# A change to a kernel

A Trainium2 kernel in Tile for eight cores. Each change is traced through the code before it is run; then its result is given, and at the end why.

## The inputs

From the reference program:

~~~python
D_MODEL = 1024
BATCH = 1
SEQ = 256
DEPTH = 2
HEAD_DIM = 64
MOBA_HEADS = D_MODEL // (2 * HEAD_DIM)
NSA_HEADS = D_MODEL // (2 * HEAD_DIM)
NSA_KV_GROUPS = 2
NSA_HPG = NSA_HEADS // NSA_KV_GROUPS
MOBA_BLOCK = 256
MOBA_TOPK = 3
CMP_LEN = 32
CMP_STRIDE = 16
SLC_BLOCK = 64
SLC_TOPN = 16
WINDOW = 512
Q_CHUNK = 128
RMS_EPS = 1e-6
NEG = -1e9
FORCE_BONUS = 1e4
MOBA_W = MOBA_HEADS * HEAD_DIM
NSA_W = NSA_HEADS * HEAD_DIM
KV_W = NSA_KV_GROUPS * HEAD_DIM
SPLITS = [MOBA_W] * 4 + [NSA_W] + [KV_W] * 6 + [3 * NSA_HEADS] + [NSA_W]
D_IN = sum(SPLITS)
kernel_name = "hybrid_moba_nsa_sandwich_adaln"
_drawn_inputs = setup_float32
def setup_float32(seed: int = 0) -> dict:
    key = jax.random.key(0)
    ks = jax.random.split(key, 16)
    L, D, dh = DEPTH, D_MODEL, HEAD_DIM
    nrm = lambda k, shape, s: jax.random.normal(k, shape, jnp.float32) * s
    return {
        "x": nrm(ks[0], (BATCH, SEQ, D), 1.0),
        "c": nrm(ks[1], (BATCH, D), 1.0),
        "w_ada": nrm(ks[2], (L, D, 3 * D), D ** -0.5),
        "b_ada": nrm(ks[3], (L, 3 * D), 0.01),
        "g_pre": 1.0 + nrm(ks[4], (L, D), 0.1),
        "g_post": 1.0 + nrm(ks[5], (L, D), 0.1),
        "w_in": nrm(ks[6], (L, D, D_IN), D ** -0.5),
        "w_out": nrm(ks[7], (L, D, D), D ** -0.5),
        "pe_k": nrm(ks[8], (L, CMP_LEN, dh), 0.1),
        "pe_v": nrm(ks[9], (L, CMP_LEN, dh), 0.1),
        "w_ck1": nrm(ks[10], (L, CMP_LEN * dh, dh), (CMP_LEN * dh) ** -0.5),
        "w_ck2": nrm(ks[11], (L, dh, dh), dh ** -0.5),
        "w_cv1": nrm(ks[12], (L, CMP_LEN * dh, dh), (CMP_LEN * dh) ** -0.5),
        "w_cv2": nrm(ks[13], (L, dh, dh), dh ** -0.5),
    }
def setup_float32(seed=0):
    import zlib
    import numpy as np
    out = dict(_drawn_inputs(seed))
    spreads = {}
    factors = {'b_ada': 3.149, 'pe_k': 8.0}
    for name, (base, spread) in spreads.items():
        noise = np.random.default_rng([zlib.crc32(name.encode()), seed]).standard_normal(out[name].shape)
        drawn = base * np.exp(spread * noise) if base else spread * noise
        out[name] = __import__('jax').numpy.asarray(drawn.astype(out[name].dtype))
    for name, factor in factors.items():
        out[name] = (out[name] * factor).astype(out[name].dtype)
    return out
def setup_inputs():
    return {k: jnp.asarray(v).astype(jnp.bfloat16) for k, v in setup_float32(0).items()}
~~~

## The kernel

This version passes the check below. Parts that the changes do not touch are left out, as marked.

~~~python
import numpy as np
import ml_dtypes
from concourse import mybir, bass
BF = mybir.dt.bfloat16
F32 = mybir.dt.float32
ACT = mybir.ActivationFunctionType
OP = mybir.AluOpType
AX = mybir.AxisListType
NEG = -float(2 ** 30)
EPS = 1e-6
C_B = 0
C_BT = 384
C_BC = 768
C_BCT = 800
# ... lines 15 to 19 left out
TBW = 1196
# ... lines 21 to 25 left out
def _tables():
# ... lines 27 to 30 left out
    tb = np.zeros((8, 128, TBW), np.float32)
    pos = np.arange(256)
    for c in range(8):
        sl = 2.0 ** (-(c + 1))
        t = tb[c]
        q0, q1 = pos[:128], pos[128:]
        def bias(q, k):
            return np.where(q[:, None] >= k[None, :], sl * k[None, :], NEG)
        t[:, 0:128] = bias(q0, q0)
        t[:, 128:384] = bias(q1, pos)
        t[:, 384:512] = bias(q0, q0).T
        t[:, 512:640] = bias(q1, q0).T
        t[:, 640:768] = bias(q1, q1).T
        kp = 16 * np.arange(15) + 31
        cb = np.full((256, 16), NEG)
        cb[:, :15] = np.where(pos[:, None] >= kp[None, :], sl * kp[None, :], NEG)
        cb[:31, 15] = 0.0
        t[:, C_BC:C_BC + 16] = cb[:128]
        t[:, C_BC + 16:C_BC + 32] = cb[128:]
        t[0:16, C_BCT:C_BCT + 256] = cb.T
# ... lines 51 to 57 left out
            for i in range(4):
                t[32 * l + 4 * c + i, C_PE + 4 * l + i] = 1.0
        for u in range(32):
            tok = 32 * c + u
            t[tok % 128, C_X + 32 * (tok // 128) + u] = 1.0
    return ta.astype(ml_dtypes.bfloat16), tb.astype(ml_dtypes.bfloat16)
def kernel(tc, ins, outs):
    nc = tc.nc
    ta_np, tb_np = _tables()
    ta_d = nc.inline_tensor(ta_np, name="tab_a")
    tb_d = nc.inline_tensor(tb_np, name="tab_b")
    pid = nc.sync.partition_id()
    V, S, P, G = nc.vector, nc.scalar, nc.tensor, nc.gpsimd
    SYNC = mybir.DependencyInfo(mybir.DependencyClass.Sync, mybir.DependencyReason.DATA)
    def nm_of(i):
        return (getattr(i, "ins", None) or i).name
    def gate(dma, after):
        tc.add_manual_dep(getattr(dma, "ins", None) or dma, nm_of(after), SYNC, reason="pace the loads")
    with tc.sbuf_pool(name="sbuf", bufs=1) as sb, tc.psum_pool(name="ps", bufs=1) as pp, tc.manual_schedule():
        def T(shape, dt, name):
            return sb.tile(shape, dt, name=name)
        def PS(name):
            return pp.tile([128, 512], F32, name="bank" + name)
        def PSB(name):
            return pp.tile([128, 512], F32, name="bank" + name)[:].bitcast(BF)
        ct = T([128, 8], BF, "ct")
        tabA = T([128, 256], BF, "tabA")
        tabB = T([128, TBW], BF, "tabB")
        wada = [T([128, 8, 384], BF, f"wada{l}") for l in range(2)]
        xr = T([128, 2, 1024], BF, "xr")
        rows = T([38, 128], BF, "rows")
        rowp = T([64, 128], BF, "rowp")
        WKV = [T([128, 8, 128], BF, f"wkv{l}") for l in range(2)]
        WQ = [T([128, 8, 128], BF, f"wq{l}") for l in range(2)]
        WV = [T([128, 8, 128], BF, f"wv{l}") for l in range(2)]
        WZ = [T([128, 8, 128], BF, f"wz{l}") for l in range(2)]
        WC1 = [T([64, 2, 4, 64], BF, f"wc1{l}") for l in range(2)]
        WC2 = [T([128, 64], BF, f"wc2{l}") for l in range(2)]
        WO = [T([128, 8, 1024], BF, f"wo{l}") for l in range(2)]
        gates = {}
        D = nc.sync.dma_start
        D(out=ct[:], in_=ins["c"][0].rearrange("(p k) -> p k", p=128))
        D(out=xr[:], in_=ins["x"][0].rearrange("(a p) f -> p a f", p=128))
        D(out=wada[0][:], in_=ins["w_ada"][0].rearrange("(p k) c -> p k c", p=128))
        A = nc.scalar.dma_start
        A(out=tabA[:], in_=ta_d[:, :])
        A(out=rows[32:38, :], in_=ins["b_ada"].rearrange("l (k p) -> (l k) p", p=128))
        A(out=rows[0:16, :], in_=ins["g_pre"].rearrange("l (k p) -> (l k) p", p=128))
        A(out=rows[16:32, :], in_=ins["g_post"].rearrange("l (k p) -> (l k) p", p=128))
        def ld_pe():
            D(out=rowp[:, 0:64], in_=ins["pe_k"].rearrange("l i d -> (l i) d"))
            D(out=rowp[:, 64:128], in_=ins["pe_v"].rearrange("l i d -> (l i) d"))
        def seg(l, dst, base, width, k0=0, k1=8):
            wi = ins["w_in"][l].rearrange("(k p) c -> p k c", p=128)
            return D(out=dst[:, k0:k1, :], in_=wi[:, k0:k1, bass.ds(pid * width + base, width)])
        def ld_kv(l, hh):
            return seg(l, WKV[l], 2560, 128, 4 * hh, 4 * hh + 4)
        def ld_qk(l):
            return seg(l, WQ[l][:, :, 0:64], 0, 64), seg(l, WQ[l][:, :, 64:128], 512, 64)
        def ld_vq(l):
            return seg(l, WV[l][:, :, 0:64], 1024, 64), seg(l, WV[l][:, :, 64:128], 2048, 64)
        def ld_z(l):
            return seg(l, WZ[l][:, :, 0:64], 1536, 64), seg(l, WZ[l][:, :, 64:128], 3352, 64)
        def ld_c(l):
            r = []
            for v, nm in enumerate(("w_ck1", "w_cv1")):
                src = ins[nm][l, bass.ds(pid * 256, 256), :].rearrange("(i d) e -> d i e", d=64)
                r.append(D(out=WC1[l][:, v, :, :], in_=src))
            r.append(D(out=WC2[l][0:64, :], in_=ins["w_ck2"][l]))
            r.append(D(out=WC2[l][64:128, :], in_=ins["w_cv2"][l]))
            return r
        def ld_o(l, i):
            r = []
            for hh in range(2):
                src = ins["w_out"][l, 512 * hh + 256 * i:512 * hh + 256 * i + 256, :].rearrange("(k p) c -> p k c", p=64)
                r.append(D(out=WO[l][64 * hh:64 * hh + 64, 4 * i:4 * i + 4, :], in_=src))
            return r
        def ld_tab():
            return D(out=tabB[:], in_=tb_d[bass.ds(pid, 1), :, :].rearrange("a p f -> p (a f)"))
        ones = T([128, 512], BF, "ones")
# ... lines 138 to 146 stand in the diff
        kcm = [T([128, 16], BF, f"kcm{l}") for l in range(2)]
        for l in range(2):
            G.memset(Vm[l][:, :, 64], 2.0)
            G.memset(Vn[l][:, :, 64], 4.0)
            G.memset(Vc[l][:], 0.0)
            G.memset(Vc[l][:, 64:65], 4.0)
            G.memset(kcm[l][:], 0.0)
        idb = tabA[:, 0:128]
        idf = T([128, 128], F32, "idf")
        btf = T([128, 128], F32, "btf")
        gm = T([128, 1], F32, "gm")
        mod_l = [T([128, 3], F32, f"modl{l}") for l in range(2)]
        mod_e = [T([128, 8, 3], F32, f"mode{l}") for l in range(2)]
        kc_l = [T([64, 8, 120], BF, f"kcl{l}") for l in range(2)]
        kc_e = [T([64, 8, 120], BF, f"kce{l}") for l in range(2)]
        kv_l = [T([128, 256], BF, f"kvl{l}") for l in range(2)]
        kv_e = [T([128, 8, 256], BF, f"kve{l}") for l in range(2)]
        hid_l = [T([128, 8, 15], BF, f"hidl{l}") for l in range(2)]
        hid_e = [T([128, 8, 15], BF, f"hide{l}") for l in range(2)]
        yT_l = [T([128, 8, 32], BF, f"ytl{l}") for l in range(2)]
        yT_e = [T([128, 8, 32], BF, f"yte{l}") for l in range(2)]
        hT0 = T([128, 8, 256], BF, "hT0")
        h_l = T([128, 8, 32], BF, "hl")
        h_e = T([128, 8, 8, 32], BF, "he")
        xo_l = T([128, 256], BF, "xol")
        xo_e = T([128, 8, 256], BF, "xoe")
        def warm(n):
            if n:
                w = PS("H")
# ... lines 176 to 182 stand in the diff
                n = cc.remote_dma_broadcast_einops(dst, src, remote_sem=sem, repeat=pat)
                cc.wait_inc(sem, n, acquire=[dst])
            def a2a(dst, src, pat="R p S f -> S p R f"):
                sem = sems.pop(0)
                n = cc.remote_dma_broadcast_einops(dst, src, remote_sem=sem, rearrange=pat)
                cc.wait_inc(sem, n, acquire=[dst])
            ld_kv(0, 0)
            ld_kv(0, 1)
            warm(9)
            cs = T([128, 8], BF, "cs")
            cth = T([128, 8], F32, "cth")
            S.activation(cth[:], ct[:], ACT.Tanh, scale=0.5)
            V.scalar_tensor_tensor(cth[:], cth[:], 1.0, ct[:], OP.add, OP.mult)
            V.tensor_scalar(cs[:], cth[:], 0.5, None, OP.mult)
            G.tensor_copy(idf[:], tabA[:, 0:128])
            G.tensor_scalar(btf[:], tabA[:, 128:256], 1.0 / 1024, None, OP.mult)
            rT = T([128, 38], F32, "rT")
            rTb = T([64, 16], BF, "rTb")
            a_t = [T([128, 8], F32, f"a{l}") for l in range(2)]
            s_t = [T([128, 8], F32, f"s{l}") for l in range(2)]
# ... lines 203 to 208 stand in the diff
                    for k in range(8):
# ... lines 210 to 216 stand in the diff
                V.tensor_copy(s_t[l][:], e[:, 0:8])
            def mod_gb(l):
                e = mod_e[l][:].rearrange("p r m -> p (r m)")
                G.tensor_tensor(gc[l][:], e[:, 16:24], rT[:, 16 + 8 * l:24 + 8 * l], OP.mult)
                G.tensor_copy(gb[l][:], gc[l][:].rearrange("p (j h) -> p h j", h=2).unsqueeze(3).to_broadcast([128, 2, 4, 32]))
            def mod_gg(l, bank):
                ps = PS(bank)
# ... lines 224 to 232 stand in the diff
            ss0 = T([128, 2], F32, "ss0")
            S.activation(junk[:], xr[:, 1, :], ACT.Square, accum_out=ss0[:, 1:2])
            V.scalar_tensor_tensor(junk1[:], xr[:, 0, :], 1.0, xr[:, 0, :], OP.mult, OP.mult, accum_out=ss0[:, 0:1])
            r0v = T([128, 2], F32, "r0v")
# ... lines 237 to 267 stand in the diff
                    for k in range(8):
                        mm = P.matmul(ps[p0:p0 + hi - lo, 0:256], W[:, k, lo:hi], hT[k], start=(k == 0), stop=(k == 7))
                    return mm
                ps_kv = PS("A")
                gates[f"kvm{l}"] = proj(ps_kv, WKV[l], 0, 128)
                gates[f"kv{l}"] = S.copy(kv_l[l][:], ps_kv[:, 0:256])
# ... lines 274 to 282 stand in the diff
                if l == 0:
                    gate(ld_c(0)[0], gates["kvm0"])
                    ld_pe()
                    ld_z(0)
                ps_q, ps_k = PS("B"), PS("C")
                for k in range(8):
                    P.matmul(ps_q[0:64, 0:256], WQ[l][:, k, 0:64], hT[k], start=(k == 0), stop=(k == 7))
                    P.matmul(ps_k[64:128, 0:256], WQ[l][:, k, 64:128], hT[k], start=(k == 0), stop=(k == 7))
                Qm = T([64, 256], BF, f"qm{l}")
                Km = T([64, 256], BF, f"km{l}")
                Qn = T([128, 256], BF, f"qn{l}")
                vmT = T([64, 256], BF, f"vmt{l}")
                V.tensor_scalar(Qm[:], ps_q[0:64, 0:256], 0.125, None, OP.mult)
                S.copy(Km[:], ps_k[64:128, 0:256])
# ... lines 297 to 304 stand in the diff
                    P.matmul(s[:, 0:128], Q[:, 0:128], K[:, 0:128], start=False, stop=False, skip_group_check=True)
                    P.matmul(s[:, 128:384], Q[:, 128:256], K[:, 0:256], start=False, stop=True, skip_group_check=True)
                    return s
                def st_max(s, nm):
                    mx = T([128, 2], F32, f"mx{nm}{l}")
                    V.reduce_max(mx[:, 0:1], s[:, 0:128], AX.X, negate=True)
                    V.reduce_max(mx[:, 1:2], s[:, 128:384], AX.X, negate=True)
                    return mx
                def st_dg(mx, nm):
                    dg = T([128, 2, 128], BF, f"dg{nm}{l}")
                    for tt in range(2):
                        V.tensor_scalar(dg[:, tt, :], idb, mx[:, tt:tt + 1], None, OP.mult)
                    return dg
                def st_T(b, Q, K):
                    st = PS(b)
                    P.matmul(st[:, 0:384], idb, tabB[:, C_BT:C_BT + 384], start=True, stop=False, skip_group_check=True)
                    P.matmul(st[:, 0:256], K[:, 0:128], Q[:, 0:256], start=False, stop=False, skip_group_check=True)
                    P.matmul(st[:, 256:384], K[:, 128:256], Q[:, 128:256], start=False, stop=False, skip_group_check=True)
                    return st
                def st_D(st, dg):
                    P.matmul(st[:, 0:256], ones[:, 0:128], dg[:].rearrange("p a b -> p (a b)"), start=False, stop=False, skip_group_check=True)
                    P.matmul(st[:, 256:384], ones[:, 0:128], dg[:, 1, :], start=False, stop=True, skip_group_check=True)
                def st_exp(st, nm):
                    pt = T([128, 384], BF, f"pt{nm}{l}")
                    S.activation(pt[:], st[:, 0:384], ACT.Exp)
                    return pt
                def st_PV(b, pt, v0, v1):
                    o = PS(b)
                    P.matmul(o[:, 0:65], pt[:, 0:128], v0, start=True, stop=True)
                    P.matmul(o[:, 65:130], pt[:, 128:256], v0, start=True, stop=False)
                    P.matmul(o[:, 65:130], pt[:, 256:384], v1, start=False, stop=True)
                    return o[:, 0:130].rearrange("p (t f) -> p t f", t=2)
                def st_rec(o, nm, g=None):
                    rc = T([128, 2], F32, f"rc{nm}{l}")
                    V.reciprocal(rc[:], o[:, :, 64])
                    if g is not None:
# ... lines 341 to 355 stand in the diff
                        P.matmul(ps[0:64, 8 * v:8 * v + 8], rowp[:, 64 * v:64 * v + 64], tabB[0:64, C_PE:C_PE + 8], start=True, stop=True)
                    V.tensor_copy(rTb[:], ps[0:64, 0:16])
                hb = T([128, 1], F32, f"hb{l}")
                ps = PS("A")
# ... lines 360 to 383 stand in the diff
                    D(out=wada[1][:, 4:8, :], in_=wa1[:, 4:8, :])
                    for i in range(2):
# ... lines 386 to 404 stand in the diff
                        P.matmul(ps_g[:, 128 * b + 64 * tt:128 * b + 64 * tt + 64], kv[:, 3 + 2 * b, 128 * tt:128 * tt + 128], tabB[:, C_SEL:C_SEL + 64], start=True, stop=True)
                for tt in range(2):
                    P.matmul(ps_g[:, 256 + 3 * tt:259 + 3 * tt], kv[0:24, 6, 128 * tt:128 * tt + 128], tabB[0:24, C_SELG:C_SELG + 3], start=True, stop=True)
                gt = T([128, 2, 3], F32, f"gt{l}")
                Kn = [kv[:, 2, :], kv[:, 4, :]]
                s_0 = st_S("G", Qn, Kn[0])
                mx_0 = st_max(s_0, "n0")
                dg_0 = st_dg(mx_0, "n0")
# ... lines 413 to 429 stand in the diff
                            P.matmul(ps[32 * j:32 * j + 32, 0:256], tabB[:, C_X + 32 * tt:C_X + 32 * tt + 32], xr[:, tt, 256 * j:256 * j + 256], start=(tt == 0), stop=(tt == 1))
# ... lines 431 to 545 stand in the diff
~~~

## The check

Each version is built for the chip and then run in the instruction-level simulator with its race detector on. The run must end, and the outputs must be finite and agree with the reference within bounds. A version can fail by a data race, a semaphore race, a deadlock, NaN or inf, wrong values, a read of memory that it has not written, or a refusal by the build. The simulator fills memory that was never written with NaN and refuses most reads of bytes that still belong to an earlier tile. Tile gives a tile its slot at its first write; tiles of one tag take their slots in the order in which the code first writes them, while other ready work may be reordered; a deadlock over slots is found when the kernel is built.

## Change 1, to the kernel above

~~~diff
--- before.py
+++ after.py
@@ -138,9 +138,10 @@
         V.memset(ones[:], 1.0)
         mhalf = T([128, 2], F32, "mhalf")
         G.memset(mhalf[:], -0.5)
-        epsr = T([128, 3], F32, "epsr")
+        epsr = T([128, 4], F32, "epsr")
         G.memset(epsr[:], 0.0)
         G.memset(epsr[:, 0:1], EPS)
+        G.memset(epsr[:, 3:4], EPS)
         Vm = [T([128, 2, 65], BF, f"vm{l}") for l in range(2)]
         Vn = [T([128, 4, 65], BF, f"vn{l}") for l in range(2)]
         Vc = [T([16, 65], BF, f"vc{l}") for l in range(2)]
@@ -176,7 +177,8 @@
                 for _ in range(n):
                     P.matmul(w[:, 0:512], ones[:, 0:128], ones[:], start=True, stop=True)
         shared = [t[:] for t in (*mod_e, *kc_e, *kv_e, *hid_e, *yT_e, h_e, xo_e)]
-        with tc.collective(replica_groups=[list(range(8))], shared_outs=shared, sems=len(shared)) as cc:
+        nsem = len(shared) + 1
+        with tc.collective(replica_groups=[list(range(8))], shared_outs=shared, sems=nsem) as cc:
             sems = list(cc.sems)
             def ag(dst, src, pat="R p f -> S p R f"):
                 sem = sems.pop(0)
@@ -203,6 +205,7 @@
             gg = [T([128, 256], F32, f"gg{l}") for l in range(2)]
             gc = [T([128, 8], F32, f"gc{l}") for l in range(2)]
             gb = [T([128, 2, 4, 32], F32, f"gb{l}") for l in range(2)]
+            mod_ps = {}
             def mod_mm(l, bank):
                 ps = PS(bank)
                 for m in range(3):
@@ -210,7 +213,9 @@
                         mm = P.matmul(ps[:, m:m + 1], wada[l][:, k, 128 * m:128 * m + 128], cs[:, k:k + 1], start=(k == 0), stop=(k == 7))
                         if m == 2 and k == 0:
                             gates[f"mm{l}"] = mm
-                return V.tensor_tensor(mod_l[l][:], ps[:, 0:3], rT[:, 32 + 3 * l:35 + 3 * l], OP.add)
+                mod_ps[l] = ps
+            def mod_add(l):
+                V.tensor_tensor(mod_l[l][:], mod_ps[l][:, 0:3], rT[:, 32 + 3 * l:35 + 3 * l], OP.add)
             def mod_as(l):
                 e = mod_e[l][:].rearrange("p r m -> p (r m)")
                 V.scalar_tensor_tensor(a_t[l][:], e[:, 8:16], 1.0, rT[:, 8 * l:8 * l + 8], OP.add, OP.mult)
@@ -224,9 +229,6 @@
                 for hh in range(2):
                     P.matmul(ps[:, 128 * hh:128 * hh + 128], gb[l][:, hh, :, :].rearrange("p j t -> p (j t)"), idf[:], start=True, stop=True)
                 S.copy(gg[l][:], ps[:, 0:256])
-            ps_r = PSB("F")
-            P.transpose(ps_r[:, 0:38], rows[:], idb[0:38, 0:38])
-            V.tensor_copy(rT[:], ps_r[:, 0:38])
             junk = T([128, 1024], BF, "junk")
             junk1 = T([128, 1024], BF, "junk1")
             junk2 = T([128, 256], F32, "junk2")
@@ -237,31 +239,38 @@
             r0 = T([128, 2], F32, "r0")
             V.tensor_scalar(r0v[:], ss0[:], 1.0 / 1024, EPS, OP.mult, OP.add)
             G.tensor_tensor(r0[:], r0v[:], mhalf[:], OP.pow)
-            warm(5)
-            gates["mod0"] = mod_mm(0, "A")
-            ag(mod_e[0][:], mod_l[0][:])
             xn = T([128, 2, 1024], BF, "xn")
             for tt in range(2):
                 V.tensor_scalar(xn[:, tt, :], xr[:, tt, :], r0[:, tt:tt + 1], None, OP.mult)
+            warm(5)
+            mod_mm(0, "A")
+            ps_r = PSB("B")
+            P.transpose(ps_r[:, 0:38], rows[:], idb[0:38, 0:38])
+            V.tensor_copy(rT[:], ps_r[:, 0:38])
+            mod_add(0)
+            ag(mod_e[0][:], mod_l[0][:])
             gate(ld_qk(0)[0], gates["mm0"])
             seg(0, WV[0][:, :, 64:128], 2048, 64)
             seg(0, WV[0][:, :, 0:64], 1024, 64)
             ld_tab()
-            tb = [PSB("F"), PSB("E")]
+            tb = [PSB("F"), PSB("E"), PSB("G")]
+            where = [(0, 0), (1, 0), (0, 1), (1, 1), (0, 2), (2, 0), (0, 3), (1, 2)]
             for k in range(8):
-                for tt in range(2):
-                    o = 256 * (k // 2) + 128 * tt
-                    P.transpose(tb[k % 2][:, o:o + 128], xn[:, tt, 128 * k:128 * k + 128], idb)
+                bk, o = where[k]
+                for tt in range(2):
+                    P.transpose(tb[bk][:, 256 * o + 128 * tt:256 * o + 128 * tt + 128], xn[:, tt, 128 * k:128 * k + 128], idb)
+            warm(3)
             mod_as(0)
             for k in range(8):
-                o = 256 * (k // 2)
-                if k % 2 == 0:
-                    V.tensor_scalar(hT0[:, k, :], tb[0][:, o:o + 256], a_t[0][:, k:k + 1], s_t[0][:, k:k + 1], OP.mult, OP.add)
+                bk, o = where[k]
+                if bk != 1:
+                    V.tensor_scalar(hT0[:, k, :], tb[bk][:, 256 * o:256 * o + 256], a_t[0][:, k:k + 1], s_t[0][:, k:k + 1], OP.mult, OP.add)
                 else:
-                    S.activation(hT0[:, k, :], tb[1][:, o:o + 256], ACT.Identity, bias=s_t[0][:, k:k + 1], scale=a_t[0][:, k:k + 1])
+                    S.activation(hT0[:, k, :], tb[bk][:, 256 * o:256 * o + 256], ACT.Identity, bias=s_t[0][:, k:k + 1], scale=a_t[0][:, k:k + 1])
             S.copy(gm[:], tabB[:, C_GM:C_GM + 1])
             xcur = T([128, 256], F32, "xcur0")
-            s0e = T([128, 1], F32, "s0e")
+            h4_ = [T([128, 4, 15], F32, f"h4{l}") for l in range(2)]
+            junk3 = T([128, 256], F32, "junk3")
             for l in range(2):
                 hT = [(hT0[:, k, :] if l == 0 else h_e[:, :, k, :]) for k in range(8)]
                 def proj(ps, W, lo, hi, p0=0):
@@ -274,9 +283,8 @@
                 kvi = kv_l[l][:].rearrange("p (i s j) -> p s i j", s=4, j=4)
                 for g in range(2):
                     kco = kc_l[l][:, :, 60 * g:60 * g + 60].rearrange("p (a s) (i j) -> p a s i j", a=2, j=4)
-                    eng = V if g == 0 else G
-                    eng.tensor_copy(kco[:, 0], kvi[64 * g:64 * g + 64, :, 0:15, :])
-                    eng.tensor_copy(kco[:, 1], kvi[64 * g:64 * g + 64, :, 1:16, :])
+                    V.tensor_copy(kco[:, 0], kvi[64 * g:64 * g + 64, :, 0:15, :])
+                    (V.tensor_copy if g == 0 else S.copy)(kco[:, 1], kvi[64 * g:64 * g + 64, :, 1:16, :])
                 a2a(kc_e[l][:], kc_l[l][:])
                 ag(kv_e[l][:], kv_l[l][:])
                 kv = kv_e[l]
@@ -297,8 +305,6 @@
                 ps_v = PS("D")
                 proj(ps_v, WV[l], 0, 128)
                 S.copy(vmT[:], ps_v[0:64, 0:256])
-                S.activation(Qn[0:64, :], ps_v[64:128, 0:256], ACT.Copy, scale=gm[0:64, :])
-                S.activation(Qn[64:128, :], ps_v[64:128, 0:256], ACT.Copy, scale=gm[64:128, :])
                 def st_S(b, Q, K):
                     s = PS(b)
                     P.matmul(s[:, 0:384], idb, tabB[:, C_B:C_B + 384], start=True, stop=False, skip_group_check=True)
@@ -341,15 +347,6 @@
                         V.tensor_tensor(rc[:], rc[:], g, OP.mult)
                     return rc
                 s_m = st_S("G", Qm, Km)
-                mx_m = st_max(s_m, "m")
-                dg_m = st_dg(mx_m, "m")
-                st_m = st_T("H", Qm, Km)
-                st_D(st_m, dg_m)
-                pt_m = st_exp(st_m, "m")
-                ps_t = PSB("F")
-                for tt in range(2):
-                    P.transpose(ps_t[:, 64 * tt:64 * tt + 64], vmT[:, 128 * tt:128 * tt + 128], idb[0:64, 0:64])
-                V.tensor_copy(Vm[l][:, :, 0:64], ps_t[:, 0:128].rearrange("p (t d) -> p t d", t=2))
                 if l == 0:
                     ps = PS("F")
                     for v in range(2):
@@ -360,24 +357,35 @@
                 for v in range(2):
                     for i in range(4):
                         P.matmul(ps[64 * v:64 * v + 64, 0:1], WC1[l][:, v, i, :], rTb[:, 8 * v + 4 * l + i:8 * v + 4 * l + i + 1], start=(i == 0), stop=(i == 3))
-                V.tensor_copy(hb[:], ps[:, 0:1])
                 ps_h = PS("C")
                 kcv = kc_e[l][:].rearrange("p r (g i j) -> p r g i j", g=2, j=4)
-                for v in range(2):
-                    for i in range(4):
-                        P.matmul(ps_h[64 * v:64 * v + 64, 0:30], WC1[l][:, v, i, :], kcv[:, v, :, :, i], start=(i == 0), stop=(i == 3))
-                gates[f"hid{l}"] = V.tensor_scalar(
-                    hid_l[l][:].rearrange("p (g r) t -> p g r t", g=2),
-                    ps_h[:, 0:30].rearrange("p (g t) -> p g t", g=2).unsqueeze(2).to_broadcast([128, 2, 4, 15]),
-                    hb[:], None, OP.add)
-                a2a(hid_e[l][:], hid_l[l][:])
+                def hidden():
+                    for v in range(2):
+                        for i in range(4):
+                            P.matmul(ps_h[64 * v:64 * v + 64, 0:30], WC1[l][:, v, i, :], kcv[:, v, :, :, i], start=(i == 0), stop=(i == 3))
+                    gates[f"hid{l}"] = S.activation(
+                        hid_l[l][:].rearrange("p (g r) t -> p g r t", g=2),
+                        ps_h[:, 0:30].rearrange("p (g t) -> p g t", g=2).unsqueeze(2).to_broadcast([128, 2, 4, 15]),
+                        ACT.Identity, bias=hb[:])
+                    a2a(hid_e[l][:], hid_l[l][:])
+                V.tensor_copy(hb[:], ps[:, 0:1])
+                mx_m = st_max(s_m, "m")
+                if l == 1:
+                    hidden()
+                S.activation(Qn[0:64, :], ps_v[64:128, 0:256], ACT.Copy, scale=gm[0:64, :])
+                S.activation(Qn[64:128, :], ps_v[64:128, 0:256], ACT.Copy, scale=gm[64:128, :])
+                st_m = st_T("H", Qm, Km)
+                dg_m = st_dg(mx_m, "m")
+                ps_t = PSB("F")
+                for tt in range(2):
+                    P.transpose(ps_t[:, 64 * tt:64 * tt + 64], vmT[:, 128 * tt:128 * tt + 128], idb[0:64, 0:64])
+                st_D(st_m, dg_m)
+                pt_m = st_exp(st_m, "m")
+                V.tensor_copy(Vm[l][:, :, 0:64], ps_t[:, 0:128].rearrange("p (t d) -> p t d", t=2))
+                if l == 0:
+                    hidden()
                 w2d = T([64, 2, 64], BF, f"w2d{l}")
                 G.tensor_copy(w2d[:], WC2[l][0:64, :].unsqueeze(1).to_broadcast([64, 2, 64]))
-                if l == 1:
-                    for i in range(2):
-                        r = ld_o(1, i)
-                        if i == 0:
-                            gate(r[0], gates["hid1"])
                 if l == 0:
                     wa1 = ins["w_ada"][1].rearrange("(p k) c -> p k c", p=128)
                     gate(D(out=wada[1][:, 0:4, :], in_=wa1[:, 0:4, :]), gates["hid0"])
@@ -386,19 +394,11 @@
                         ld_o(0, i)
                     ld_kv(1, 0)
                     ld_kv(1, 1)
-                    mod_gb(0)
                 else:
-                    mod_gb(1)
-                ps_z = PS("E")
-                proj(ps_z, WZ[l], 0, 128)
-                sz = T([128, 256], F32, f"sz{l}")
-                S.activation(sz[:], ps_z[:, 0:256], ACT.Tanh, scale=0.5)
-                V.scalar_tensor_tensor(sz[:], sz[:], 1.0, ps_z[:, 0:256], OP.add, OP.mult)
-                o_m = st_PV("D", pt_m, Vm[l][:, 0, :], Vm[l][:, 1, :])
-                rc_m = st_rec(o_m, "m")
-                y = T([128, 2, 128], BF, f"y{l}")
-                for tt in range(2):
-                    S.activation(y[:, tt, 0:64], o_m[:, tt, 0:64], ACT.Copy, scale=rc_m[:, tt:tt + 1])
+                    for i in range(2):
+                        r = ld_o(1, i)
+                        if i == 0:
+                            gate(r[0], gates["hid1"])
                 ps_g = PS("A")
                 for b in range(2):
                     for tt in range(2):
@@ -413,17 +413,85 @@
                 s_1 = st_S("C", Qn, Kn[1])
                 mx_1 = st_max(s_1, "n1")
                 dg_1 = st_dg(mx_1, "n1")
-                st_0 = st_T("B", Qn, Kn[0])
-                st_D(st_0, dg_0)
                 S.copy(Vn[l][:, :, 0:64], ps_g[:, 0:256].rearrange("p (a d) -> p a d", a=4))
                 S.activation(gt[:], ps_g[:, 256:262].rearrange("p (t j) -> p t j", t=2), ACT.Tanh, scale=0.5)
+                o_m = st_PV("D", pt_m, Vm[l][:, 0, :], Vm[l][:, 1, :])
+                st_0 = st_T("B", Qn, Kn[0])
+                ps_z = PS("E")
+                proj(ps_z, WZ[l], 0, 128)
+                sz = T([128, 256], F32, f"sz{l}")
+                st_D(st_0, dg_0)
                 pt_0 = st_exp(st_0, "n0")
+                rc_m = st_rec(o_m, "m")
                 V.tensor_scalar(gt[:], gt[:], 1.0, None, OP.add)
                 st_1 = st_T("H", Qn, Kn[1])
                 st_D(st_1, dg_1)
+                hx = T([128, 15], F32, f"hx{l}")
+                G.tensor_tensor(h4_[l][:], hid_e[l][:, 0:4, :], hid_e[l][:, 4:8, :], OP.add)
+                G.tensor_tensor(h4_[l][:, 0:2, :], h4_[l][:, 0:2, :], h4_[l][:, 2:4, :], OP.add)
+                G.tensor_tensor(hx[:], h4_[l][:, 0, :], h4_[l][:, 1, :], OP.add)
+                h2 = T([128, 15], F32, f"h2{l}")
+                G.tensor_tensor(h2[:], hx[:], hx[:], OP.mult)
+                G.tensor_scalar(h2[:], h2[:], 0.044715, 1.0, OP.mult, OP.add)
+                G.tensor_tensor(h2[:], h2[:], hx[:], OP.mult)
+                S.activation(h2[:], h2[:], ACT.Tanh, scale=0.7978845608028654)
                 pt_1 = st_exp(st_1, "n1")
-                mod_gg(l, "A")
-                if l == 0:
+                y = T([128, 2, 128], BF, f"y{l}")
+                for tt in range(2):
+                    S.activation(y[:, tt, 0:64], o_m[:, tt, 0:64], ACT.Copy, scale=rc_m[:, tt:tt + 1])
+                S.activation(sz[:], ps_z[:, 0:256], ACT.Tanh, scale=0.5)
+                hg = T([128, 15], BF, f"hg{l}")
+                V.scalar_tensor_tensor(hg[:], h2[:], 1.0, hx[:], OP.add, OP.mult)
+                o_0 = st_PV("G", pt_0, Vn[l][:, 0, :], Vn[l][:, 1, :])
+                ps_c = PS("A")
+                P.matmul(ps_c[:, 0:15], w2d[:].rearrange("p a b -> p (a b)"), hg[0:64, :], start=True, stop=True)
+                P.matmul(ps_c[0:15, 64:128], hg[64:128, :], WC2[l][64:128, :], start=True, stop=True)
+                V.tensor_scalar(kcm[l][:, 0:15], ps_c[:, 0:15], 0.5, None, OP.mult)
+                V.tensor_scalar(Vc[l][0:15, 0:64], ps_c[0:15, 64:128], 0.5, None, OP.mult)
+                s_c = PS("C")
+                P.matmul(s_c[:, 0:32], idb, tabB[:, C_BC:C_BC + 32], start=True, stop=False, skip_group_check=True)
+                for tt in range(2):
+                    P.matmul(s_c[:, 16 * tt:16 * tt + 16], Qn[:, 128 * tt:128 * tt + 128], kcm[l][:], start=False, stop=(tt == 1), skip_group_check=True)
+                rc_0 = st_rec(o_0, "n0", gt[:, :, 1])
+                mx_c = T([128, 2], F32, f"mxc{l}")
+                V.reduce_max(mx_c[:], s_c[:, 0:32].rearrange("p (t f) -> p t f", t=2), AX.X, negate=True)
+                dg_c = st_dg(mx_c, "c")
+                V.scalar_tensor_tensor(sz[:], sz[:], 1.0, ps_z[:, 0:256], OP.add, OP.mult)
+                acc = T([128, 2, 64], F32, f"acc{l}")
+                for tt in range(2):
+                    S.activation(acc[:, tt, :], o_0[:, tt, 0:64], ACT.Copy, scale=rc_0[:, tt:tt + 1])
+                o_1 = st_PV("D", pt_1, Vn[l][:, 2, :], Vn[l][:, 3, :])
+                st_c = PS("B")
+                P.matmul(st_c[0:16, 0:256], idb[0:16, 0:16], tabB[0:16, C_BCT:C_BCT + 256], start=True, stop=False, skip_group_check=True)
+                P.matmul(st_c[0:16, 0:256], kcm[l][:], Qn[:], start=False, stop=False, skip_group_check=True)
+                P.matmul(st_c[0:16, 0:256], ones[:, 0:16], dg_c[:].rearrange("p a b -> p (a b)"), start=False, stop=True, skip_group_check=True)
+                pt_c = T([16, 256], BF, f"ptc{l}")
+                S.activation(pt_c[:], st_c[0:16, 0:256], ACT.Exp)
+                rc_1 = st_rec(o_1, "n1", gt[:, :, 2])
+                for tt in range(2):
+                    V.scalar_tensor_tensor(acc[:, tt, :], o_1[:, tt, 0:64], rc_1[:, tt:tt + 1], acc[:, tt, :], OP.mult, OP.add)
+                ob = PS("G")
+                for tt in range(2):
+                    P.matmul(ob[:, 65 * tt:65 * tt + 65], pt_c[:, 128 * tt:128 * tt + 128], Vc[l][:], start=True, stop=True)
+                o_c = ob[:, 0:130].rearrange("p (t f) -> p t f", t=2)
+                rc_c = st_rec(o_c, "c", gt[:, :, 0])
+                for tt in range(2):
+                    V.scalar_tensor_tensor(y[:, tt, 64:128], o_c[:, tt, 0:64], rc_c[:, tt:tt + 1], acc[:, tt, :], OP.mult, OP.add)
+                mod_gb(l)
+                ps_y = PSB("F")
+                for tt in range(2):
+                    gates[f"yt{l}"] = P.transpose(ps_y[:, 128 * tt:128 * tt + 128], y[:, tt, :], idb)
+                V.tensor_tensor(yT_l[l][:].rearrange("p a b -> p (a b)"), ps_y[:, 0:256], sz[:], OP.mult)
+                a2a(yT_e[l][:], yT_l[l][:])
+                mod_gg(l, "C")
+                if l == 0:
+                    mod_mm(1, "A")
+                    mod_add(1)
+                    ag(mod_e[1][:], mod_l[1][:])
+                    gate(ld_qk(1)[0], gates["yt0"])
+                    ld_vq(1)
+                    ld_c(1)
+                    ld_z(1)
                     ps = PS("E")
                     for tt in range(2):
                         for j in range(4):
@@ -431,115 +499,63 @@
                     S.copy(xcur[:], ps[:, 0:256])
                     sx = T([128, 1], F32, "sx0")
                     S.activation(junk[:, 0:256], xcur[:], ACT.Square, accum_out=sx[:])
-                hx = T([128, 15], F32, f"hx{l}")
-                V.tensor_reduce(hx[:], hid_e[l][:].rearrange("p r t -> p t r"), AX.X, OP.add)
-                h2 = T([128, 15], F32, f"h2{l}")
-                V.tensor_tensor(h2[:], hx[:], hx[:], OP.mult)
-                V.tensor_scalar(h2[:], h2[:], 0.044715, 1.0, OP.mult, OP.add)
-                V.tensor_tensor(h2[:], h2[:], hx[:], OP.mult)
-                S.activation(h2[:], h2[:], ACT.Tanh, scale=0.7978845608028654)
-                hg = T([128, 15], BF, f"hg{l}")
-                V.scalar_tensor_tensor(hg[:], h2[:], 1.0, hx[:], OP.add, OP.mult)
-                ps_c = PS("A")
-                P.matmul(ps_c[:, 0:15], w2d[:].rearrange("p a b -> p (a b)"), hg[0:64, :], start=True, stop=True)
-                P.matmul(ps_c[0:15, 64:128], hg[64:128, :], WC2[l][64:128, :], start=True, stop=True)
-                V.tensor_scalar(kcm[l][:, 0:15], ps_c[:, 0:15], 0.5, None, OP.mult)
-                V.tensor_scalar(Vc[l][0:15, 0:64], ps_c[0:15, 64:128], 0.5, None, OP.mult)
-                s_c = PS("C")
-                P.matmul(s_c[:, 0:32], idb, tabB[:, C_BC:C_BC + 32], start=True, stop=False, skip_group_check=True)
-                for tt in range(2):
-                    P.matmul(s_c[:, 16 * tt:16 * tt + 16], Qn[:, 128 * tt:128 * tt + 128], kcm[l][:], start=False, stop=(tt == 1), skip_group_check=True)
-                mx_c = T([128, 2], F32, f"mxc{l}")
-                V.reduce_max(mx_c[:], s_c[:, 0:32].rearrange("p (t f) -> p t f", t=2), AX.X, negate=True)
-                dg_c = st_dg(mx_c, "c")
-                o_0 = st_PV("G", pt_0, Vn[l][:, 0, :], Vn[l][:, 1, :])
-                rc_0 = st_rec(o_0, "n0", gt[:, :, 1])
-                acc = T([128, 2, 64], F32, f"acc{l}")
-                for tt in range(2):
-                    S.activation(acc[:, tt, :], o_0[:, tt, 0:64], ACT.Copy, scale=rc_0[:, tt:tt + 1])
-                st_c = PS("E")
-                P.matmul(st_c[0:16, 0:256], idb[0:16, 0:16], tabB[0:16, C_BCT:C_BCT + 256], start=True, stop=False, skip_group_check=True)
-                P.matmul(st_c[0:16, 0:256], kcm[l][:], Qn[:], start=False, stop=False, skip_group_check=True)
-                P.matmul(st_c[0:16, 0:256], ones[:, 0:16], dg_c[:].rearrange("p a b -> p (a b)"), start=False, stop=True, skip_group_check=True)
-                pt_c = T([16, 256], BF, f"ptc{l}")
-                S.activation(pt_c[:], st_c[0:16, 0:256], ACT.Exp)
-                o_1 = st_PV("D", pt_1, Vn[l][:, 2, :], Vn[l][:, 3, :])
-                rc_1 = st_rec(o_1, "n1", gt[:, :, 2])
-                for tt in range(2):
-                    V.scalar_tensor_tensor(acc[:, tt, :], o_1[:, tt, 0:64], rc_1[:, tt:tt + 1], acc[:, tt, :], OP.mult, OP.add)
-                ob = PS("B")
-                for tt in range(2):
-                    P.matmul(ob[:, 65 * tt:65 * tt + 65], pt_c[:, 128 * tt:128 * tt + 128], Vc[l][:], start=True, stop=True)
-                o_c = ob[:, 0:130].rearrange("p (t f) -> p t f", t=2)
-                rc_c = st_rec(o_c, "c", gt[:, :, 0])
-                for tt in range(2):
-                    V.scalar_tensor_tensor(y[:, tt, 64:128], o_c[:, tt, 0:64], rc_c[:, tt:tt + 1], acc[:, tt, :], OP.mult, OP.add)
-                if l == 0:
-                    mod_mm(1, "A")
-                ps_y = PSB("F")
-                for tt in range(2):
-                    gates[f"yt{l}"] = P.transpose(ps_y[:, 128 * tt:128 * tt + 128], y[:, tt, :], idb)
-                gates[f"y{l}"] = V.tensor_tensor(yT_l[l][:].rearrange("p a b -> p (a b)"), ps_y[:, 0:256], sz[:], OP.mult)
-                a2a(yT_e[l][:], yT_l[l][:])
-                if l == 0:
-                    ag(mod_e[1][:], mod_l[1][:])
-                    ps = PS("G")
-                    P.matmul(ps[:, 0:1], btf[:], sx[:], start=True, stop=True)
-                    V.tensor_scalar(s0e[:], ps[:, 0:1], EPS, None, OP.add)
-                    gate(ld_qk(1)[0], gates["yt0"])
-                    ld_vq(1)
-                    ld_c(1)
-                    ld_z(1)
-                warm(4)
+                else:
+                    warm(4)
                 ps_o = PS("B")
                 for k in range(8):
                     for j in range(4):
                         P.matmul(ps_o[32 * j:32 * j + 32, 0:256], yT_e[l][:, k, :], WO[l][:, k, 256 * j:256 * j + 256], start=(k == 0), stop=(k == 7))
                 t1 = T([128, 256], F32, f"t1{l}")
-                stt = T([128, 3], F32, f"stt{l}")
-                st2 = T([128, 3], F32, f"st2{l}")
+                stt = T([128, 4], F32, f"stt{l}")
+                st2 = T([128, 4], F32, f"st2{l}")
                 rp = T([128, 1], F32, f"rp{l}")
+                ns = 4 if l == 0 else 1
+                V.tensor_tensor(t1[:], ps_o[:, 0:256], gg[l][:], OP.mult)
                 S.activation(junk[:, 0:256], ps_o[:, 0:256], ACT.Square, accum_out=stt[:, 0:1])
-                V.tensor_tensor(t1[:], ps_o[:, 0:256], gg[l][:], OP.mult)
-                if l == 0:
-                    S.activation(junk[:, 256:512], t1[:], ACT.Square, accum_out=stt[:, 2:3])
+                if l == 0:
                     V.scalar_tensor_tensor(junk2[:], xcur[:], 2.0, t1[:], OP.mult, OP.mult, accum_out=stt[:, 1:2])
-                ns = 3 if l == 0 else 1
+                    G.tensor_copy(stt[:, 3:4], sx[:])
+                    V.scalar_tensor_tensor(junk3[:], t1[:], 1.0, t1[:], OP.mult, OP.mult, accum_out=stt[:, 2:3])
                 warm(3)
                 ps = PS("G")
                 P.matmul(ps[:, 0:ns], btf[:], stt[:, 0:ns], start=True, stop=True)
                 V.tensor_tensor(st2[:, 0:ns], ps[:, 0:ns], epsr[:, 0:ns], OP.add)
                 G.tensor_tensor(rp[:], st2[:, 0:1], mhalf[:, 0:1], OP.pow)
                 if l == 0:
+                    e = mod_e[1][:].rearrange("p r m -> p (r m)")
+                    mod_as(1)
+                    ab = T([128, 2, 4, 32], F32, "ab")
+                    sbb = T([128, 2, 4, 32], F32, "sbb")
+                    V.tensor_copy(ab[:], a_t[1][:].rearrange("p (j h) -> p h j", h=2).unsqueeze(3).to_broadcast([128, 2, 4, 32]))
+                    V.tensor_copy(sbb[:], s_t[1][:].rearrange("p (j h) -> p h j", h=2).unsqueeze(3).to_broadcast([128, 2, 4, 32]))
+                    ps_a = PS("C")
+                    for hh in range(2):
+                        P.matmul(ps_a[:, 128 * hh:128 * hh + 128], ab[:, hh, :, :].rearrange("p j t -> p (j t)"), idf[:], start=True, stop=True)
+                    ps_t = PS("F")
+                    P.matmul(ps_t[:, 0:256], idf[:], sbb[:].rearrange("p h j t -> p (h j t)"), start=True, stop=False, skip_group_check=True)
+                    arow = T([128, 256], F32, "arow")
+                    S.copy(arow[:], ps_a[:, 0:256])
                     u1 = T([128, 1], F32, "u1")
                     r1 = T([128, 1], F32, "r1")
                     V.scalar_tensor_tensor(u1[:], st2[:, 2:3], rp[:], st2[:, 1:2], OP.mult, OP.add)
-                    V.scalar_tensor_tensor(u1[:], u1[:], rp[:], s0e[:], OP.mult, OP.add)
+                    V.scalar_tensor_tensor(u1[:], u1[:], rp[:], st2[:, 3:4], OP.mult, OP.add)
                     G.tensor_tensor(r1[:], u1[:], mhalf[:, 0:1], OP.pow)
                     xn1 = T([128, 256], F32, "xn1")
                     V.scalar_tensor_tensor(xn1[:], t1[:], rp[:], xcur[:], OP.mult, OP.add)
                     xcur = xn1
-                    mod_as(1)
                     hb1 = T([128, 256], BF, "hb1")
-                    V.tensor_scalar(hb1[:], xcur[:], r1[:], None, OP.mult)
+                    V.scalar_tensor_tensor(hb1[:], xcur[:], r1[:], arow[:], OP.mult, OP.mult)
                     warm(8)
-                    ps_t = PSB("F")
                     for hh in range(2):
-                        P.transpose(ps_t[:, 128 * hh:128 * hh + 128], hb1[:, 128 * hh:128 * hh + 128], idb)
-                    hv = h_l[:].rearrange("p (j h) t -> p h j t", h=2)
-                    tmp = T([128, 2, 4, 32], F32, "htmp")
-                    pt4 = ps_t[:, 0:256].rearrange("p (h j t) -> p h j t", h=2, j=4)
-                    for hh in range(2):
-                        av = a_t[1][:].rearrange("p (j h) -> p h j", h=2)[:, hh, :].unsqueeze(2).to_broadcast([128, 4, 32])
-                        V.tensor_tensor(tmp[:, hh], pt4[:, hh], av, OP.mult)
-                    for hh in range(2):
-                        sv = s_t[1][:].rearrange("p (j h) -> p h j", h=2)[:, hh, :].unsqueeze(2).to_broadcast([128, 4, 32])
-                        gates["h1"] = V.tensor_tensor(hv[:, hh], tmp[:, hh], sv, OP.add)
+                        P.matmul(ps_t[:, 128 * hh:128 * hh + 128], hb1[:, 128 * hh:128 * hh + 128], idb, start=False, stop=(hh == 1), skip_group_check=True)
+                    V.tensor_copy(h_l[:].rearrange("p (j h) t -> p h j t", h=2), ps_t[:, 0:256].rearrange("p (h j t) -> p h j t", h=2, j=4))
                     ag(h_e[:].rearrange("p r k t -> p r (k t)"), h_l[:].rearrange("p k t -> p (k t)"))
                     warm(9)
                 else:
-                    V.scalar_tensor_tensor(xo_l[:], t1[:], rp[:], xcur[:], OP.mult, OP.add)
-                    ag(xo_e[:], xo_l[:])
+                    for q in range(2):
+                        sl = slice(64 * q, 64 * q + 64)
+                        V.scalar_tensor_tensor(xo_l[sl, :], t1[sl, :], rp[sl, :], xcur[sl, :], OP.mult, OP.add)
+                        ag(xo_e[sl], xo_l[sl, :])
         for j in range(4):
             eng = nc.sync if j % 2 == 0 else nc.scalar
             eng.dma_start(out=outs[0][0].rearrange("(r t) f -> t r f", t=32)[:, :, 256 * j:256 * j + 256], in_=xo_e[32 * j:32 * j + 32, :, :])
~~~

### Trace

1. The diff in order.
 - `epsr` grows to `[128, 4]`, with column 3 set to EPS.
 - The collective gets `len(shared) + 1` semaphores.
 - `mod_mm` is split into `mod_mm` and `mod_add`, joined by `mod_ps`.
 - The `rT` transpose moves from bank F to bank B and later in the code. `xn` moves earlier.
 - The layer 0 transposes spread over banks F, E, G through `where`. `s0e` goes; `h4_` and `junk3` arrive.
 - The `kco` copies leave G for V and S.
 - `Qn`, the MoBA chain, the hidden projection and the `ld_o(1)` loads are reordered. The hidden add moves to S.
 - The z projection, `hx` chain, compressed branch, `mod_gg` and `mod_mm(1)` are reordered. `st_c` moves to B, `ob` to G.
 - The statistics get a fourth column.
 - The layer 1 modulation becomes `arow` plus an accumulation in bank F.
 - The last gather is split over partition halves.

2. Semaphores. `shared` holds five pairs plus `h_e` and `xo_e`, which is 12, so `nsem` is 13. The calls pop as follows: mod0, kc0, kv0, hid0, yT0, mod1, h, kc1, kv1, hid1, yT1, and then two for `xo`. That is 13, with no pop from an empty list and no semaphore used twice. Every core runs the same Python order, so index i means the same transfer on all eight.

3. `rT` and bank A at the start. Does anything read `rT` before its new place? `mod_add(0)` comes after `V.tensor_copy(rT[:], ps_r[:, 0:38])`, and `mod_as(0)` and `mod_gb` come later still. The lines between the old and new places (`ss0`, `r0v`, `r0`, `xn`, `mod_mm`) do not touch it. `mod_ps[0]` keeps bank A until `mod_add(0)`, and the next A tile is `ps_kv`. Bank B's `ps_r` is read before `ps_q` takes B.

4. `where` by hand. k=0,2,4,6 go to bank F at offsets 0,1,2,3. k=1,3,7 go to E at 0,1,2. k=5 goes to G at 0. No pair repeats. The highest end is 256*3+256 = 1024 BF16 elements, exactly 2 KiB, one bank. The readers use the same `bk, o`; `bk != 1` covers F and G on V, and E goes to S. All eight `hT0[:, k, :]` are written.

5. `kco` copies. For g=1 the source is partitions 64 to 127 of `kv_l` and the target partitions 0 to 63. V and S each take one input of shape [64, 4, 15, 4]; both sides are SBUF BF16. The halves `kco[:, 0]` and `kco[:, 1]` are disjoint, and both precede `a2a(kc_e...)`.

6. Bank order inside the loop, with one slot per name. Could a new tile be first written before the old one's last read in code order?
 - A: `ps_kv` (read by `kv_l`), hb's `ps` (read by `hb`), `ps_g` (read by `Vn`, `gt`), `ps_c` (read by `kcm`, `Vc`), then `mod_mm(1)` (read by `mod_add(1)`). Each read precedes the next writer.
 - B: `ps_q`, `st_0` (read by `pt_0`), `st_c` (read by `pt_c`), `ps_o`.
 - C: `ps_k`, `ps_h` (read in `hidden()`), `s_1` (read by `mx_1`), `s_c` (read by `mx_c`), `mod_gg`, then `ps_a`, after `S.copy(gg[l][:], ...)`.
 - D: `ps_v` (read by `vmT` and both `Qn` lines), `o_m` (read by `rc_m` and `y`), `o_1`. The `y` copies stand before `st_PV("D", pt_1, ...)`.
 - E: `tb[1]`, `ps_z` (last read by the `sz` product), then the `C_X` product.
 - F: `tb[0]`, the `pe` tile, `ps_t` (read into `Vm`), `ps_y`, the new `ps_t` (read into `h_l`).
 - G: `tb[2]`, `s_m` (read by `mx_m`), `s_0`, `o_0` (read by `rc_0`, `acc`), `ob`, the statistics.
 - H: warm, `st_m`, `st_1`, warm; each exp precedes the next writer.
 No cycle appears. Layer 1 starts after layer 0's last reads of each bank.

7. `hidden()`. It closes over `ps_h`, `kcv`, `hb`, `l` of the current trip and is called once in that trip. In layer 1 it is called after `V.tensor_copy(hb[:], ps[:, 0:1])`; in layer 0 later. `gates["hid0"]` and `gates["hid1"]` exist before their `gate` calls. The S input is `[128, 2, 4, 15]` from PSUM with a repeated dimension, and the bias is `[128, 1]` FP32. The Trainium skill gives ACTIVATE a per-partition pointer bias, and ScalarE may read PSUM.

8. Sync queue. Could a gated load wait on something needing a later load? `hid0` needs `ld_c(0)` and `ld_pe`, both issued earlier; `kvm0` needs `ld_kv(0)`. `yt0` comes from transposes of `y`, whose inputs were loaded earlier, and is set before its gate. `mod_mm(1)` needs `wada[1]`, queued before. `hid1` needs `ld_c(1)`, queued in layer 0. No loop. The dropped keys `mod0`, `y0`, `y1`, `h1` have no reader left.

9. G chain. `h4_` sums 8 to 4, `h4_[:, 0:2]` adds `2:4`, and `hx` adds the last two, so all eight shares are summed. Every operand is SBUF. The Trainium skill warns of stale reads between Pool instructions across cores' partitions; here each lane reads its own partition, and the order along the G chain comes from Tile's semaphores. `h2` then goes to S and `hg` to V, with semaphores from Tile.

10. Fourth statistics column. In layer 0, column 0 is written by S, 1 and 2 by V, 3 by `G.tensor_copy(stt[:, 3:4], sx[:])`, so `stt[:, 0:4]` is fully written. `epsr` is [EPS, 0, 0, EPS], and `st2[:, 3:4]` equals the old `s0e`. In layer 1 `ns` is 1 and only column 0 is touched.

11. New modulation. `ab[p, h, j, t]` is a[p, 2j+h]. The product with `idf` gives `ps_a[32j+t, 128h+p]` = a[p, 2j+h], the layout of `xcur`. `hb1` is x·r·a. In F, `idf` times `sbb` gives s[p, 2j+h] at column 128h+32j+t, with `start=True` over 256 columns. The two products with `idb` add the transpose of `hb1` at the same columns.
 Is the open group cleared meanwhile? Under the Trainium skill, a `first_mm` matmul clears only its own bank and quadrants; `warm(8)` writes H, and no other F tile starts before the read. The bits are set by the first product, so both later products add. `h_l` reads `(h j t)` into `(j h) t`: k=2j+h, as `hT` expects. The mixed FP32 and BF16 products each have matching operand types and write FP32.

12. Tile names. `hb1` serves both the BF16 tile of layer 0 and `hb` of layer 1. The first is last read by the F products in layer 0, before `hb` is written in layer 1. Even as one shared tag, that order holds. New names `h40`, `h41`, `junk3`, `ab`, `sbb`, `arow` collide with none printed. SBUF growth is a few KiB, with the large tiles summing far below 208 KiB.

13. Split gather. q=0 writes `xo_l[0:64]` and sends into `xo_e[0:64]`, q=1 uses 64 to 127. Sources and targets are disjoint, each with its own semaphore and its own `acquire=[dst]`. The four output loads of 32 rows each lie inside one half and follow both waits. `xo_e` is in `shared` as a whole. How the builder treats a half of a shared tile is not printed; `kc_e` already uses a 64-partition transfer, though starting at 0.

14. Weighing. No fault was followed to a failure. The riskiest new access is the accumulation into bank F held open across `warm(8)`; it closes with `start=False` into columns set by the `sbb` product, in a bank nobody else starts. The split gather at partition 64 is the residual doubt. The forecast is a pass.

Verdict before the run: it passes the check (chance of passing: 90 in 100).

### Result

The version passed the check.

## Why change 1 passed

A near version was refused by the build:

~~~text
ValueError: I-688: Engine Pool is invalid for TensorScalarPtr instruction. Must be DVE. A scalar_tensor_tensor runs only on the Vector engine (DVE), and the compiler refuses the program. Use nc.vector.scalar_tensor_tensor
~~~

From that version to this one:

~~~diff
--- before.py
+++ after.py
@@ -538,6 +538,6 @@
                     u1 = T([128, 1], F32, "u1")
                     r1 = T([128, 1], F32, "r1")
-                    G.scalar_tensor_tensor(u1[:], st2[:, 2:3], rp[:], st2[:, 1:2], OP.mult, OP.add)
-                    G.scalar_tensor_tensor(u1[:], u1[:], rp[:], st2[:, 3:4], OP.mult, OP.add)
+                    V.scalar_tensor_tensor(u1[:], st2[:, 2:3], rp[:], st2[:, 1:2], OP.mult, OP.add)
+                    V.scalar_tensor_tensor(u1[:], u1[:], rp[:], st2[:, 3:4], OP.mult, OP.add)
                     G.tensor_tensor(r1[:], u1[:], mhalf[:, 0:1], OP.pow)
                     xn1 = T([128, 256], F32, "xn1")
~~~

The near version's message decides the closest call: a `scalar_tensor_tensor` "runs only on the Vector engine (DVE)". The two lines that differ are the `u1` lines. With `G.scalar_tensor_tensor` the build refused the program (I-688, Engine Pool); here both are `V.scalar_tensor_tensor`. This rule comes from the message. The neighbouring work left on G is `tensor_tensor`, `tensor_scalar`, `tensor_copy` and `memset`, all on SBUF operands, which the build accepted. `st2` is first brought out of PSUM by `V.tensor_tensor(st2[:, 0:ns], ps[:, 0:ns], epsr[:, 0:ns], OP.add)`, so G's `pow` on `rp` reads SBUF only.

The values hold too. `st2[:, 3:4]` is the `btf` product of `sx` plus `epsr[:, 3:4]` = EPS, which is what `s0e` held, and `G.tensor_copy(stt[:, 3:4], sx[:])` writes the column before the matmul reads it.

In bank F the `sbb` product has `start=True` over all 256 columns; both `idb` products use `start=False` and so add. By the PSUM skill page, only a `first_mm` matmul or a transpose of 1- or 2-byte elements in that bank could clear the bits, and no other F tile is opened before `h_l` is copied out.

The 13 semaphores match 13 transfers, the last two being the halves of `xo_e`, each acquired by its own `wait_inc`.

On a chip. No chip run of this version is shown, and a pass in the simulator leaves that open.

The trace in hindsight. The passing forecast rests on steps 2, 6, 10 and 11, which hold when recounted: 12 shared tiles, 13 pops. One step contains a false word. Step 13 says "four output loads"; they are stores to `outs[0]`. No step asked which engine takes `scalar_tensor_tensor`, the rule on which the near version broke; step 9 checked G's operands for memory and partitions only. The result settles step 13's doubt about a transfer starting at partition 64. Step 11 takes `idf` to be the identity, which the printed lines do not show; the uses of `hb1` and the `wada[1]` loads behind steps 8 and 12 are printed.

To carry over. When a change moves small elementwise work between the Vector engine and GpSimd, check that each instruction form exists on the new engine, `scalar_tensor_tensor` being Vector only, as well as that no operand is in PSUM.
